# A change to a kernel

A Trainium2 kernel in Tile. Each change is traced through the code before it is run; then its result is given, and at the end why.

## The inputs

From the reference program:

~~~python
D_MODEL = 1024
BATCH = 1
SEQ = 512
DEPTH = 2
GRID_W = 64
CTX_LEN = 256
HEAD_DIM = 64
ATTN_W = D_MODEL // 2
N_Q_HEADS = ATTN_W // HEAD_DIM
N_KV_HEADS = max(1, N_Q_HEADS // 4)
GQA_GROUP = N_Q_HEADS // N_KV_HEADS
KV_W = N_KV_HEADS * HEAD_DIM
ROPE_AXIS_DIM = HEAD_DIM // 2
ROPE_THETA = 10000.0
Q_BLOCK = 128
FOURIER_W = D_MODEL // 4
FOURIER_GROUPS = 4
FOURIER_GROUP_DIM = FOURIER_W // FOURIER_GROUPS
HYENA_W = D_MODEL - ATTN_W - FOURIER_W
HYENA_BANDS = 16
HYENA_EMB = 1 + 2 * HYENA_BANDS
HYENA_FILTER_W = 64
HYENA_FAST_DECAY = 0.3
HYENA_SLOW_DECAY = 1.5
HYENA_TARGET = 1e-2
MIX_W = ATTN_W + FOURIER_W + HYENA_W
Q0 = 0
K0 = ATTN_W
V0 = K0 + KV_W
F0 = V0 + KV_W
H0 = F0 + FOURIER_W
IN_W = H0 + 3 * HYENA_W
D_FF = int(math.ceil(8 * D_MODEL / 3 / 128)) * 128
NORM_EPS = 1e-6
DEPTH_2 = 1
N_HEADS_DIL = D_MODEL // (2 * HEAD_DIM)
N_HEADS_NA = D_MODEL // (2 * HEAD_DIM)
WIDTH_DIL = N_HEADS_DIL * HEAD_DIM
WIDTH_NA = N_HEADS_NA * HEAD_DIM
NA_Q_ROWS = 4
def setup_inputs(seed=0):
    out = dict(first_inputs(seed))
    for name, value in second_inputs(seed + 1).items():
        if name != "x":
            out[name + "_2"] = value
    return out
def setup_inputs(seed=0):
    import zlib
    import numpy as np
    out = dict(_drawn_inputs(seed))
    spreads = {}
    factors = {'g_q': 8.0,
     'g_k': 8.0,
     'b_hy_conv': 7.871,
     'hy_b1': 2.955,
     'hy_fr1': 8.0,
     'hy_b2': 3.051,
     'hy_fr2': 8.0,
     'b_ffn_conv': 2.693,
     'g_out_dil_2': 3.976,
     'g_out_na_2': 4.962,
     'norm_ffn_g_2': 3.495,
     'b_group_2': 8.0,
     'b_router_2': 8.0,
     'norm_final_g_2': 2.915}
    for name, (base, spread) in spreads.items():
        noise = np.random.default_rng([zlib.crc32(name.encode()), seed]).standard_normal(out[name].shape)
        drawn = base * np.exp(spread * noise) if base else spread * noise
        out[name] = jnp.asarray(drawn.astype(out[name].dtype))
    for name, factor in factors.items():
        out[name] = (out[name] * factor).astype(out[name].dtype)
    return out
~~~

## The kernel

This version passes the check below. Parts that the changes do not touch are left out, as marked.

~~~python
import math
from collections import deque
from contextlib import contextmanager
import numpy as np
import concourse.bass as bass
import concourse.tile as tile
from concourse import mybir
F32 = mybir.dt.float32
F32R = mybir.dt.float32r
I32 = mybir.dt.int32
BF16 = mybir.dt.bfloat16
AF = mybir.ActivationFunctionType
# ... lines 13 to 33 left out
def consts():
# ... lines 35 to 44 left out
    for r in range(4):
        c_, s_ = trig(np.outer(4 * n128 + r, n128), 1024)
        hf.append(np.stack([c_, s_], 1))
        hi.append(np.stack([c_.T, s_.T], 1))
        c_, s_ = trig(np.outer(4 * n128 + r, n128), 512)
        tf.append(np.stack([s_, c_, -s_], 1))
# ... lines 51 to 68 left out
    for n in (512, 256):
# ... lines 70 to 77 left out
        zs.append(z[p])
        ds.append(dec[p].reshape(n // 128, 128, 256))
# ... lines 80 to 111 left out
class Vecs:
    def __init__(s):
        s.parts, s.off, s.n = [], {}, 0
    def add(s, name, a):
        a = np.asarray(a)
        if a.shape[0] < 128:
            a = np.concatenate([a, np.zeros((128 - a.shape[0],) + a.shape[1:], a.dtype)], 0)
        s.off[name] = (s.n, a.shape[1])
        s.parts.append(a)
        s.n += a.shape[1]
# ... lines 122 to 125 left out
def pack(I):
    I = {k: np.asarray(v) for k, v in I.items()}
# ... lines 128 to 158 left out
    for i in range(2):
        w = I["w_in"][i]
        win.append(np.concatenate([kchunk(w[:, 0:512], 512), kchunk(w[:, 512:768], 256), kchunk(w[:, 768:], 128)], 0))
# ... lines 162 to 201 left out
class FM:
    def __init__(s, K, nb, c=True, name="f"):
# ... lines 204 to 217 left out
    def part(s, p, kb, g):
        return s.xb(p, kb) if g == "x" else s.cb(p, kb)
    def mv(s, kb, g):
        return s.part(0, kb, g), s.part(1, kb, g)
# ... lines 222 to 225 left out
class Kern:
    def __init__(K, tc, A, off, out, dbg=None):
        K.tc, K.nc, K.A, K.off, K.out = tc, tc.nc, A, off, out
        K.dbg = dbg or {}
        K.n = 0
        K.bal = 0.0
        K.gate = None
        K.marks = []
    def pg(K, shape, dt, name):
        return K.pp.tile(shape, dt, tag="pg", name=name)
    def bank(K, shape, dt=F32, name="ps", tag="b"):
        return K.ps.tile(shape, dt, tag=tag, name=name, bufs=K.PS[tag])
    @contextmanager
    def psum(K, **tags):
        with K.tc.tile_pool(name="ps", bufs=1, space=PSUM, reuse_waits="tile") as K.ps:
            K.PS = tags
            yield
    def sm(K, shape, name, dt=F32, bufs=4):
        return K.sp.tile(shape, dt, tag=name, name=name, bufs=bufs)
    def t2(K, shape, name, dt=F32):
        return K.sq.tile(shape, dt, tag="t2", name=name, bufs=K.B_t2)
    def te(K, shape, name, dt=F32):
        return K.sq.tile(shape, dt, tag="te", name=name, bufs=K.B_te)
    def v(K, name, a=0, b=None):
        o, n = K.off[name]
        return K.cv[:, o + a:o + (n if b is None else b)]
    def phase(K, name):
        K.marks.append((name, K.nc.cur_bb.bb.instructions[-1].name))
# ... lines 254 to 260 left out
        K.lastmm = mm(out, st[1], mv[0], start=False, stop=stop)
    def wload(K, src, pg=None, off=None, pool=False):
        nc = K.nc
        raw = K.wp.tile([128, 1024], F32, tag="raw", name="raw", bufs=K.NRAW)
        if off is None:
            nc.sync.dma_start(raw, src)
        else:
            nc.gpsimd.indirect_dma_start(out=raw, out_offset=None, in_=src, in_offset=bass.IndirectOffsetOnAxis(ap=off, axis=0))
        if pg:
            hi, lo = pg([128, 1024], F32R, "whx"), pg([128, 1024], F32R, "wlx")
        else:
            hi = K.wp.tile([128, 1024], F32R, tag="whi", name="whi", bufs=K.NW)
            lo = K.wp.tile([128, 1024], F32R, tag="wlo", name="wlo", bufs=K.NW)
        nc.scalar.activation(hi, raw, AF.Copy)
        (nc.gpsimd if pool else nc.vector).tensor_tensor(lo, raw, hi.bitcast(F32), op=ALU.subtract)
# ... lines 276 to 279 left out
    def split(K, hi, lo, src, eng=None):
# ... lines 281 to 283 left out
    def rsqrt(K, v, n, mul, add, name="rs", bufs=4):
        nc = K.nc
        s = K.sm([128, n], name + "s", bufs=bufs)
        nc.vector.tensor_scalar(s, v, mul, add, op0=ALU.mult, op1=ALU.add)
# ... lines 288 to 293 left out
        K.cv = K.cp.tile([128, nv], F32, name="cv")
        nc.sync.dma_start(K.cv, A["cv"])
        K.ident = K.cp.tile([128, 128], F32, name="ident")
        nc.sync.dma_start(K.ident, A["ident"])
        K.identr = K.cp.tile([128, 128], F32R, name="identr")
        nc.vector.tensor_copy(K.identr, K.ident)
        K.nf = 0
        K.sgn = K.cp.tile([128, 19], F32, name="sgn")
        nc.sync.dma_start(K.sgn, A["sgn"])
        K.alt = K.cp.tile([128, 4, 4], F32R, name="alt")
        nc.vector.tensor_copy(K.alt.rearrange("p a b -> p (a b)"), K.sgn[:, 0:16])
        K.hyrn = [[None, None], [None, None]]
        K.hyk = [[None, None], [None, None]]
        K.hyq = [[None, None], [None, None]]
        K.cs = K.cp.tile([128, 8, 32], F32, name="cs")
# ... lines 309 to 311 left out
        K.mhalf = K.cp.tile([128, 16], F32, name="mhalf")
        nc.vector.memset(K.mhalf, -0.5)
        K.md = [[K.dp.tile([2, 1024], F32, name=f"md{i}{g}") if g in (2, 5) else None for g in range(6)] for i in range(2)]
        K.mc = [[None if g in (2, 5) else K.cp.tile([128, 8, 2], F32, name=f"mc{i}{g}") for g in range(6)] for i in range(2)]
        K.xd = K.dp.tile([768, 1024], F32, name="xd")
    def setup3(K):
        K.rope = K.cp.tile([128, 2, 4, 64], F32, name="rope")
# ... lines 319 to 323 left out
    def mod(K, i, groups, ahead=False, tag="m"):
        nc, A = K.nc, K.A
        for g in groups:
            ps = K.bank([128, 256], name="mps", tag=tag)
            for k in range(8):
                w = K.rm.tile([128, 1024], F32, tag="rawm", name="wm", bufs=K.NRM) if ahead else K.pg([128, 1024], F32, "wm")
                d = nc.sync.dma_start(w, A["wmod"][i, k * 128:k * 128 + 128, g * 1024:g * 1024 + 1024])
                if ahead:
# ... lines 332 to 362 left out
        K.nc.scalar.activation(junk, src, AF.Square, accum_out=ss)
    def to_h(K, xs, tb0, h, cols, dst=None):
# ... lines 365 to 370 left out
        for j, x in enumerate(xs):
            t = dst[j] if dst else K.pg([128, 1024], F32, "xn")
            nc.vector.tensor_scalar(t, x, r[:, j:j + 1], None, op0=ALU.mult)
            xn.append(t)
# ... lines 375 to 377 left out
        for kp in range(4):
            ps = K.bank([128, 2, 256], name="tps", tag="T")
            for q in range(2):
# ... lines 381 to 388 left out
                if B is None:
# ... lines 390 to 400 left out
    def gated(K, ins, gate=None):
        gate = gate or K.gate
        if gate is not None:
# ... lines 404 to 406 left out
    def ldr(K, shape, name, src, pg=None):
# ... lines 408 to 419 left out
    def butterfly(K, X, sg, names, pg=None):
        A, B = X
        pg = pg or K.pg
        Va = pg([128, 2, 2, 256], F32, names + "a")
        Vb = pg([128, 2, 2, 256], F32, names + "b")
        add, sub = ALU.add, ALU.subtract
# ... lines 426 to 433 left out
    def sums(K, P, names, pg=None):
        out = []
        for j in range(2):
# ... lines 437 to 439 left out
            out.append(t)
# ... lines 441 to 446 left out
        nc.vector.tensor_scalar(a, ps, b, fr, op0=ALU.add, op1=ALU.mult)
# ... lines 448 to 457 left out
    def whi(K, shape, dt, name):
        return K.wp.tile(shape, dt, tag="whi", name=name, bufs=K.NW)
    def wlo(K, shape, dt, name):
        return K.wp.tile(shape, dt, tag="wlo", name=name, bufs=K.NW)
    def filters(K):
# ... lines 463 to 472 left out
        for g in range(2):
            dec.append(K.pg([128, 1024], F32, f"dec{g}").rearrange("p (a b) -> p a b", a=4))
# ... lines 475 to 477 left out
        for p in range(2):
            nc.scalar.activation(hn[:, p, :, 0], hf[p][:, :, 1].bitcast(F32), AF.Copy, scale=-1.0)
            hf.append(hn[:, p])
        yield
        h2 = []
        for g in range(2):
# ... lines 484 to 489 left out
            h1 = K.t2([128, 512], "hh1")
            K.sin(h1[:m, :n], p1[:m, :n], K.v("hy_b1")[:m], K.v("hy_fr1")[:m])
            yield
# ... lines 493 to 496 left out
            h2.append(K.t2([128, 512], "hh2"))
            K.sin(h2[g][:m, :n], p2[:m, :n], K.v("hy_b2")[:m], K.v("hy_fr2")[:m])
            yield
        for i, g in ((0, 0), (0, 1), (1, 0)):
            r = slice(64 * i, 64 * i + 64)
            yield from K.filter(i, g, h2[g][r], w3[r], dec[g], hf)
    def filter(K, i, g, h2, w3, dec, hf):
# ... lines 504 to 508 left out
        for b in range(nb):
# ... lines 510 to 516 left out
            ab = K.t2([128, 2, 256], "hab")
# ... lines 518 to 526 left out
            kts.append(kt)
            yield
        for b in range(nb):
# ... lines 530 to 539 left out
            Fs.append(f)
            yield
        ae = K.te([128, 512], "altr")[:nb]
        nc.scalar.activation(ae, alt, AF.Copy)
        fin = K.bank([128, 24], name="fin")
        al, asum = fin[:, 0:16].rearrange("p (q c b) -> p c q b", q=2, c=2), fin[:, 16:18]
# ... lines 546 to 554 left out
        K.hyrn[i][g] = rn
# ... lines 556 to 559 left out
        K.hyq[i][g] = e
# ... lines 561 to 575 left out
        K.hyk[i][g] = kd
        for j, t in enumerate(V):
            nc.sync.dma_start(kd[j], t.rearrange("p a b c -> p (a b c)"))
        yield
    def dwconv(K, dst, ps, w, n):
        nc = K.nc
        nc.scalar.activation(dst, ps, AF.Identity, scale=w[1], bias=w[3])
        nc.vector.scalar_tensor_tensor(dst[:, 1:n], ps[:, 0:n - 1], w[0], dst[:, 1:n], op0=ALU.mult, op1=ALU.add)
        nc.vector.scalar_tensor_tensor(dst[:, 0:n - 1], ps[:, 1:n], w[2], dst[:, 0:n - 1], op0=ALU.mult, op1=ALU.add)
    def fm_prod(K, h, w, g, tag="b"):
        n = 512 if g == "x" else 256
        ps = K.bank([128, n], name="fps", tag=tag)
# ... lines 588 to 590 left out
    def mixer_in(K, i, pair, h, last):
# ... lines 592 to 595 left out
        T1 = K.t2([128, 2, 4, 64], "rt1")
        T2 = K.t2([128, 2, 4, 64], "rt2")
# ... lines 598 to 612 left out
        for p in range(3):
            pair(p)
            run(4)
            for tb in (2 * p, 2 * p + 1):
                if tb in tbs:
# ... lines 618 to 623 left out
                    side.extend(st[1:])
        wkv = [K.wk(K.wload(A["win"][i, 4 + j]), 256) for j in range(2)]
        kr = [K.te([128, 4, 2, 64], "krx"), K.te([128, 4, 2, 64], "krc")]
        for tb in range(6):
# ... lines 628 to 640 left out
            if tb == 3:
                side.extend(K.k_steps(i, q, kr[0], 0, T1, T2))
            if tb == 5:
                side.extend(K.k_steps(i, q, kr[1], 1, T1, T2))
        K.fd = K.dp.tile([6, 128, 1024], F32, name=f"fd{i}")
# ... lines 646 to 676 left out
        K.gate = K.lastmm
# ... lines 678 to 682 left out
        T, H = shape
# ... lines 684 to 691 left out
    def q_steps(K, i, q, ps, tb, T1, T2):
# ... lines 693 to 703 left out
        def s2():
            if tb < 4:
                z = K.t2([128, 1, 8, 64], "qz")
# ... lines 707 to 712 left out
        def s3():
            c0 = (tb % 4) * 128
            for hq in range(2):
                t = K.t2([128, 4, 2, 64], "qt", F32R)
# ... lines 717 to 728 left out
    def k_steps(K, i, q, x, c, T1, T2):
        nc = K.nc
        T = 2 if c else 4
# ... lines 732 to 739 left out
        def s2():
            if not c:
                z = K.t2([128, 4, 2, 64], "kz")
# ... lines 743 to 750 left out
        def s3(tb):
            t = K.t2([128, 2, 2, 2, 64], "kt", F32R)
# ... lines 753 to 788 left out
    def attn_unit(K, q, main, extra, vmain, vextra, dst, f32=False):
# ... lines 790 to 793 left out
        for j in range(2):
# ... lines 795 to 799 left out
            if bias is None:
# ... lines 801 to 805 left out
            E.append(e)
            sp.append(s)
# ... lines 808 to 818 left out
        for j in range(2):
            nc.scalar.activation(E[j], sp[j], AF.Exp, bias=nm[:, j:j + 1], scale=1.0 if main[j][3] is None else -1.0,
# ... lines 821 to 868 left out
        for b in range(nb):
            js = [j for j in range(2) if main[j][4] <= b < main[j][4] + main[j][0] // 128]
            c = slice(js[0] * 128, js[-1] * 128 + 128)
            for t in (hi, lo):
                mm.append((po[:, c], vmain[b], t[:, b, c], len(js)))
        if extra:
            for b in range(2):
                for p in range(2):
                    mm.append((po, vextra[b], xl[:, p, b], 2))
# ... lines 878 to 880 left out
        t = K.t2([64, 256], "pvl")
# ... lines 882 to 890 left out
    def attention(K, i, q, mixA, last):
# ... lines 892 to 894 left out
        def out(hi, lo):
            def dst(a, b):
                if b is None:
                    K.split(hi, lo, a)
                    return
                f = K.t2([128, 128], "pvf")
# ... lines 901 to 905 left out
        for qb in range(4 if last else 6):
            for hp in range(4):
# ... lines 908 to 917 left out
                yield
    def fourier(K, i, out, last, pg, t2):
# ... lines 920 to 923 left out
        wf = t2([128, 2, 256], "wf")
# ... lines 925 to 935 left out
        yield
        for g in (["x"] if last else ["x", "c"]):
            nb = 4 if g == "x" else 2
            ab = []
            for r in range(nb):
# ... lines 941 to 947 left out
                ab.append((tl[0][:, r % 2], tl[1][:, r % 2]))
                if r % 2:
                    yield
            for ob in range(2):
                P = {}
                for r0 in range(0, nb, 2):
# ... lines 954 to 963 left out
                    yield
                y = t2([128, 512], "foy")
                if g == "x":
                    e = t2([128, 2, 256], "foe")
                    nc.scalar.activation(e[:, 0, 0:128], P[2][:, 0:128], AF.Copy)
                    nc.scalar.activation(e[:, 1], P[3], AF.Copy)
                    ac = t2([128, 2, 256], "foac")
# ... lines 971 to 976 left out
                else:
                    m = 2.0 ** 0.5
                    y = y[:, 0:256]
                    e = t2([128, 128], "foe")
# ... lines 981 to 983 left out
                K.split(out.part(0, ob, g), out.part(1, ob, g), y)
                yield
    def hyena(K, i, out, last, pg, t2):
# ... lines 987 to 989 left out
        for gi, g in enumerate(["x"] if last else ["x", "c"]):
# ... lines 991 to 1002 left out
            for j in range(nb // 2):
                t = pg([128, 2, 2, 256], F32, f"kt{j}")
                K.gated(nc.sync.dma_start(t.rearrange("p a b c -> p (a b c)"), K.hyk[i][gi][j]))
                kt.append(t)
            ut = [pg([128, 4, 256], F32R, f"ut{z}") for z in range(2)]
            for r in range(nb):
# ... lines 1009 to 1012 left out
                if r % 2:
                    yield
            Sm = []
            for j in range(nb // 2):
                t = pg([128, 2, 2, 256], F32, f"us{j}")
                e = t2([128, 2, 256], "hue")
# ... lines 1019 to 1027 left out
                Sm.append(t)
                yield
            V = K.butterfly(Sm, 1, "uv", pg) if nb == 4 else Sm
            yield
            for v, k in zip(V, kt):
                m = pg([128, 2, 2, 256], F32, "um")
                for j in range(2):
# ... lines 1035 to 1038 left out
                    yield
# ... lines 1040 to 1051 left out
            yield
            for cb in range(2):
# ... lines 1054 to 1066 left out
                t = t2([128, 512], "hyt")[:, :n]
# ... lines 1068 to 1073 left out
                for r in range(nb):
# ... lines 1075 to 1085 left out
                    if r % 2:
                        yield
                nc.vector.tensor_tensor(t, t, x0[:, cb, 0:n], op=ALU.mult)
                K.split(out.part(0, cb, g), out.part(1, cb, g), t)
                yield
# ... lines 1091 to 1094 left out
    def down(K, y, tbs, items, first, tag="b"):
        nc = K.nc
        n = len(items)
        for tb in tbs:
# ... lines 1099 to 1113 left out
        xs = {}
        for tb in tbs:
# ... lines 1116 to 1118 left out
    def pair(K, i, w, p, y, xs, h, G, cols, last=False):
        nc = K.nc
        tb = (2 * p, 2 * p + 1)
# ... lines 1122 to 1135 left out
        K.to_h([xs[t] for t in tb], tb[0], h, cols, ys)
    def grows(K, i, w, last):
        return [K.mrow(i, 5 if w else 2, tb) for tb in ((0,) if last else (0, 4))]
    def ffn(K, i, pair, h, y, last, tail, filler):
# ... lines 1140 to 1144 left out
        def flush(pend):
            items = []
            for act, j0 in pend:
                for b in range(2):
                    w = K.wload(A["wdown"][i, j0 + b])
                    items.append(((lambda tb, act=act, b=b: act.st(b, tb)), w))
# ... lines 1151 to 1153 left out
        for j in range(NFF):
# ... lines 1155 to 1170 left out
            for g in gs:
                n = 512 if g == "x" else 256
                t = []
                for s in range(2):
# ... lines 1175 to 1177 left out
                    t.append(c)
                nc.scalar.activation(t[0], t[0], AF.Silu)
                nc.gpsimd.tensor_tensor(t[1], t[0], t[1], op=ALU.mult)
                K.split(act.part(0, j % 2, g), act.part(1, j % 2, g), t[1])
            if j % 2 == 1:
# ... lines 1183 to 1185 left out
                pend.append((act, j - 1))
        K.gate = K.lastmm
# ... lines 1188 to 1192 left out
    def layer(K, i):
        nc, A = K.nc, K.A
        last = i == 1
        K.share = 0.5 if last else 0.3
# ... lines 1197 to 1200 left out
        def wpool():
            return tc.tile_pool(name="wp", bufs=1)
        with wpool() as K.wp:
# ... lines 1204 to 1231 left out
            if i == 0:
                yd = K.dp.tile([6, 128, 1024], F32, name="yd")
                with K.psum(S=3, T=2, o=1, m=1, b=1):
# ... lines 1235 to 1237 left out
                    def outA(tb, hf):
                        def f():
                            if hf == 0:
                                K.ya = K.wp.tile([128, 1024], F32, tag="raw", name="ya", bufs=K.NRAW)
# ... lines 1242 to 1249 left out
                    for n, _ in enumerate(K.attention(i, q, mixA, last)):
                        if n % 4 < 2 and side:
                            side.popleft()()
                        if n % 4 == 3:
                            side.extend([outA(n // 4, hf) for hf in range(2)])
# ... lines 1255 to 1262 left out
        if i == 1:
            with tc.tile_pool(name="fx", bufs=1) as fx:
# ... lines 1265 to 1268 left out
                def side():
                    yield from K.fourier(i, mixF, last, fpg, ft2)
                    K.phase(f"hy{i}")
                    yield from K.hyena(i, mixH, last, fpg, ft2)
# ... lines 1273 to 1276 left out
        with wpool() as K.wp:
            if i == 0:
                with K.psum(b=7, m=1):
                    K.phase(f"hy{i}")
                    K.drive(K.fourier(i, mixF, last, K.pg, K.t2), K.hyena(i, mixH, last, K.pg, K.t2), 1)
# ... lines 1282 to 1306 left out
        K.xs = K.xload(tbs, i == 0)
        K.G = K.grows(i, 0, i == 1)
        K.down(y, tbs, [((lambda tb, b=b: (mixF if b < 2 else mixH).st(b % 2, tb)), ws[b]) for b in range(4)], False)
    def second(K, h):
        nc, A = K.nc, K.A
        y, xs, G = K.y, K.xs, K.G
        K.mf = [K.pg([128, 2, 512], F32, f"mf{b}") for b in range(4)]
        K.acc = [K.t2([128, 512], f"acc{b}") for b in range(2)]
        mix = FM(K, 8, False, "mix2")
        with K.psum(S=3, T=2, o=1, b=2):
# ... lines 1317 to 1319 left out
            for p in range(2):
                K.pair(1, 1, p, y, xs, h, G, (K.v("gm2"), None), True)
                for kb in (2 * p, 2 * p + 1):
# ... lines 1323 to 1325 left out
                    V.append(K.vsplit(ps))
# ... lines 1327 to 1332 left out
            for n in range(8):
                K.phase(f"head{n}")
                side = deque(K.head_steps(n + 1, h, T)) if n < 7 else deque()
                if n == 3:
                    vf = []
                    side.extend([(lambda j=j: K.vna(j, h, vf)) for j in range(4)])
                if n == 6:
                    side.extend([(lambda b=b: K.mix_split(mix, b)) for b in range(4)])
                if n == 7:
                    K.w2raw = []
                    for k in range(4):
                        t = K.pg([128, 1024], F32, "w2raw")
                        nc.sync.dma_start(t, A["wout2"][4 + k])
                        K.w2raw.append(t)
                    ro = K.branch_norm(0)
                    xs = {}
                    for half in range(2):
# ... lines 1350 to 1355 left out
                        side.extend([(lambda tb=tb, out=out: out(tb)) for tb in range(4)])
                        if half == 0:
                            side.extend([(lambda b=b: K.mix_split(mix, b)) for b in range(4, 7)])
# ... lines 1359 to 1361 left out
                if n == 3:
                    V = []
                    for kb in range(4):
# ... lines 1365 to 1367 left out
                        V.append(K.vsplit(ps))
# ... lines 1369 to 1371 left out
        ps = K.bank([128, 4], name="oss")
        for tb in range(4):
# ... lines 1374 to 1394 left out
    def vna(K, j, h, vf):
        w = K.wk(K.wload(K.A["win2"][20 + j]), 128)
        ps = K.fm_prod(h, w, "x")
# ... lines 1398 to 1401 left out
        vf.append(t)
# ... lines 1403 to 1406 left out
        K.nc.scalar.activation(hi, f, AF.Copy, scale=gain)
        K.nc.vector.scalar_tensor_tensor(lo, f, gain, hi.bitcast(F32), op0=ALU.mult, op1=ALU.subtract)
    def head_steps(K, n, h, T):
        nc, A = K.nc, K.A
        br, hp = divmod(n, 4)
        T[n] = [None] * 4
        def qk(s):
# ... lines 1414 to 1416 left out
            lo = K.px([128, 2, 512], F32R, "s2l") if s else K.t2([128, 512], "qlo", F32R)
# ... lines 1418 to 1433 left out
        def bias():
            bt = []
            for hh in range(2):
# ... lines 1437 to 1442 left out
                bt.append(b)
            T[n][3] = bt
        return [lambda: qk(0), lambda: qk(1), bias]
    def heads(K, n, T, V, side):
# ... lines 1447 to 1449 left out
        fb = K.mf[n // 2][:, n % 2]
        acc = K.acc[br]
        for qp in range(2):
            def tokv(ap):
                return K.perm(ap)[:, 32 * qp:32 * qp + 32, :] if br else ap[:, qp * 256:qp * 256 + 256]
            def locv(ap):
                return K.loc(ap) if br else ap
            for hh in range(2):
                main = []
                k0 = 0
                for j in range(2):
                    qb = 2 * qp + j
                    if br == 0:
                        m, kb, o = 512, 0, 384 - qb * 128
                    else:
                        m, kb, o = ((256, 0, 384), (384, 0, 0), (384, 1, 0), (256, 2, 640))[qb]
                        k0 = qp
                    main.append((m, KH[:, hh, kb * 128:kb * 128 + m], KL[:, hh, kb * 128:kb * 128 + m], bt[hh][:, o:o + m], kb - k0))
                nb = 4 if br == 0 else 3
                vst = [V[k0 + b][:, 2 * hp + hh].rearrange("p a b -> p (a b)") for b in range(nb)]
                def dst(a, b, hh=hh):
                    r = slice(64 * hh, 64 * hh + 64)
                    nc.vector.tensor_tensor(tokv(fb[r]), locv(a), locv(b), op=ALU.add)
                K.attn_unit([Q[:, hh, (2 * qp + j) * 128:(2 * qp + j) * 128 + 128] for j in range(2)], main, None, vst, None, dst)
                if side:
                    side.popleft()()
            f = tokv(fb)
            if hp == 0:
                nc.gpsimd.tensor_tensor(tokv(acc), f, f, op=ALU.mult)
            else:
                sq = K.t2([128, 256], "pvs")
                nc.gpsimd.tensor_tensor(locv(sq), f, f, op=ALU.mult)
                nc.gpsimd.tensor_tensor(tokv(acc), tokv(acc), locv(sq), op=ALU.add)
    def second_tail(K, mix, xs):
        nc, A = K.nc, K.A
        mo = K.pg([128, 512], F32, "moec")
        nc.sync.dma_start(mo, A["moec"])
        wr = K.pg([128, 8, 20], F32, "wrt")
        nc.sync.dma_start(wr.rearrange("p k n -> p (k n)"), A["wrt"])
        nc.gpsimd.tensor_tensor(wr, wr, K.v("gf2").unsqueeze(2).to_broadcast([128, 8, 20]), op=ALU.mult)
        K.eqm = K.rp.tile([128, 256], BF16, name="eqm")
        nc.scalar.activation(K.eqm, mo[:, 128:384], AF.Copy)
        lg = K.rp.tile([128, 4, 20], F32, name="rlg")
        G = K.row(A["grow"][1:2], "gfin")
        gf = K.row(A["grow"][0:1], "gf2")
        xnd = K.dp.tile([512, 1024], F32, name="xnd")
        K.yb = [K.dp.tile([n * 128 + 1, 1024], F32, name=f"yb{n}") for n in (17, 4)]
        z = K.pg([1, 1024], F32, "zrow")
        nc.gpsimd.memset(z, 0.0)
        for n, y in zip((17, 4), K.yb):
            nc.scalar.dma_start(y[n * 128:n * 128 + 1, :], z)
        lt = K.bank([128, 4, 20], name="rtp", tag="r")
        K.phase("wout2")
        ws = [K.wconv(t, False) for t in K.w2raw]
        ro = K.branch_norm(1)
        K.wstream(5)
        for tb in range(4):
            K.out2(xs[tb], mix, 4, tb, ws, ro[:, tb:tb + 1])
            K.route_in(xs[tb], tb, gf, xnd, wr, lt, lg)
        K.phase('route')
        K.wstream(K.WDEPTH)
        idx, wrow, pos, tl, sl, wsl, nov = K.route(lg, mo)
        K.phase('moe')
        K.wrow = wrow
        fin = K.order[-2:]
        S = K.pg([128, 2, 4, 128], F32R, "fS")
        T = {}
        def scatter_from():
            io = mo[:, 0:128]
            for z, j in enumerate(fin):
                m, u = K.rp.tile([128, 2, 4], F32, name=f"fm{z}"), K.rp.tile([128, 4], F32, name=f"fu{z}")
                nc.vector.tensor_scalar(m, tl, float(j), None, op0=ALU.is_equal)
                t = K.rp.tile([128, 2, 4], F32, name=f"ft{z}")
                nc.vector.scalar_tensor_tensor(t, sl, 1.0, m, op0=ALU.add, op1=ALU.mult)
                nc.vector.tensor_tensor(u, t[:, 0], t[:, 1], op=ALU.add)
                nc.vector.tensor_scalar(u, u, 1.0, None, op0=ALU.subtract)
                o = K.pg([128, 4, 128], F32, "fo")
                nc.vector.tensor_tensor(o, io.unsqueeze(1).to_broadcast([128, 4, 128]), u.unsqueeze(2).to_broadcast([128, 4, 128]),
                                        op=ALU.is_equal)
                ps = K.bank([128, 4, 128], name="fsp", tag="T")
# ... lines 1530 to 1583 stand in the diff
                nc.vector.scalar_tensor_tensor(xs[tb], xs[tb], r, G, op0=ALU.mult, op1=ALU.mult)
            nc.sync.dma_start(K.out[tb * 128:tb * 128 + 128, :], xs[tb])
    def route_in(K, x, tb, gf, xnd, wr, lt, lg):
        nc = K.nc
        xt = K.pg([128, 8, 128], F32, "xt")
        for h in range(2):
            ps = K.bank([128, 4, 128], name="rxt", tag="T")
            for k in range(4):
                nc.tensor.transpose(ps[:, k], x[:, (4 * h + k) * 128:(4 * h + k) * 128 + 128], K.ident)
            K.ev(xt[:, 4 * h:4 * h + 4], ps)
        for k in range(8):
            nc.tensor.matmul(lt[:, tb], xt[:, k], wr[:, k], start=(k == 0), stop=(k == 7))
        ss = K.sm([128, 1], "mss")
        K.sumsq(x, ss)
        r = K.rsqrt(ss, 1, 1.0 / D, EPS, "mr")
        nc.vector.scalar_tensor_tensor(lg[:, tb], lt[:, tb], r, K.v("bgr"), op0=ALU.mult, op1=ALU.add)
        xn = K.pg([128, 1024], F32, "xn")
        nc.vector.scalar_tensor_tensor(xn, x, r, gf, op0=ALU.mult, op1=ALU.mult)
        nc.sync.dma_start(xnd[tb * 128:tb * 128 + 128, :], xn)
    def route(K, lg, mo):
        nc = K.nc
        tt, ts, stt = nc.vector.tensor_tensor, nc.vector.tensor_scalar, nc.vector.scalar_tensor_tensor
        red = nc.vector.tensor_reduce
        def sm(shape, name, dt=F32):
            return K.rp.tile([128] + shape, dt, name=name)
        io, e16, r15, tok, dsc, wc = mo[:, 0:128], mo[:, 384:400], mo[:, 400:416], mo[:, 416:420], mo[:, 420:424], mo[:, 424:466]
        dv = dsc.unsqueeze(1).to_broadcast([128, 4, 4])
        def first_max(v, name):
            m, o, t = sm([4], name + "m"), sm([4, 4], name + "o"), sm([4], name + "t")
            red(m, v, axis=AX.X, op=ALU.max)
            tt(o, v, m.unsqueeze(2).to_broadcast([128, 4, 4]), op=ALU.is_equal)
            tt(o, o, dv, op=ALU.mult)
            red(t, o, axis=AX.X, op=ALU.max)
            tt(o, o, t.unsqueeze(2).to_broadcast([128, 4, 4]), op=ALU.is_equal)
            return m, o
        gm, go = first_max(lg[:, :, 0:4], "rg")
        ge, gw = sm([4, 4], "rge"), sm([4], "rgw")
        tt(ge, lg[:, :, 0:4], gm.unsqueeze(2).to_broadcast([128, 4, 4]), op=ALU.subtract)
        nc.scalar.activation(ge, ge, AF.Exp)
        tmp = sm([4, 4, 4], "rtmp")
        tt(tmp, lg[:, :, 4:20].rearrange("p t (g e) -> p t e g", g=4), go.unsqueeze(2).to_broadcast([128, 4, 4, 4]), op=ALU.mult)
        el = sm([4, 4], "rel")
        red(el, tmp, axis=AX.X, op=ALU.add)
        m1, o1 = first_max(el, "ra")
        e2 = sm([4, 4], "re2")
        stt(e2, o1, -1e30, el, op0=ALU.mult, op1=ALU.add)
        m2, o2 = first_max(e2, "rb")
        OH = sm([2, 4, 4, 4], "roh")
        for c, o in enumerate((o1, o2)):
            tt(OH[:, c], o.unsqueeze(2).to_broadcast([128, 4, 4, 4]), go.unsqueeze(3).to_broadcast([128, 4, 4, 4]), op=ALU.mult)
        OH = OH.rearrange("p c t g e -> p c (t g e)")
        M = sm([64], "rM", BF16)
        tt(M, OH[:, 0], OH[:, 1], op=ALU.add)
        R = K.bank([128, 96], name="rank", tag="r2")
        tri, one = K.eqm[:, 0:128], K.eqm[:, 128:256]
        nc.tensor.matmul(R[:, 0:64], tri, M, start=True, stop=False)
        for b in (1, 2, 3):
            nc.tensor.matmul(R[:, 16 * b:64], one, M[:, 0:64 - 16 * b], start=False, stop=b == 3)
        for b in range(4):
            nc.tensor.matmul(R[:, 64:80], one, M[:, 16 * b:16 * b + 16], start=b == 0, stop=b == 3)
        rk, n = R[:, 0:64], R[:, 64:80]
        o = sm([32], "ro")
        nc.vector.memset(o[:, 0:16], 0.0)
        ov = o[:, 16:32]
        ts(ov, n, 128.0, None, op0=ALU.is_gt)
        stt(ov, n, 256.0, ov, op0=ALU.is_gt, op1=ALU.add)
        stt(ov, n, 384.0, ov, op0=ALU.is_gt, op1=ALU.add)
        a = o
        for j, d in enumerate((1, 2, 4, 8)):
            b = sm([32], f"rp{j}")
            nc.vector.memset(b[:, 0:16], 0.0)
            tt(b[:, 16:32], a[:, 16:32], a[:, 16 - d:32 - d], op=ALU.add)
            a = b
        inc = a[:, 16:32]
        pre = a[:, 15:31]
        nov = sm([1], "rnov", I32)
        nc.vector.tensor_copy(nov, inc[:, 15:16])
        g, hi = sm([64], "rg1"), sm([64], "rhi")
        ts(g, rk, 128.0, None, op0=ALU.is_ge)
        stt(hi, rk, 256.0, g, op0=ALU.is_ge, op1=ALU.add)
# ... lines 1664 to 1685 left out
        pi = K.bank([128, 24], name="ridx", tag="r2")
        for j in range(8):
            nc.tensor.matmul(pi, B[:, j], At[:, j // 4, j % 4], start=(j == 0), stop=(j == 7))
        idx = sm([24], "ridx", I32)
        nc.vector.tensor_copy(idx, pi)
        j7 = io[:, 0:7].unsqueeze(2).to_broadcast([128, 7, 16])
        u, w = sm([7, 16], "ru"), sm([7, 16], "rw7")
        tt(u, j7, pre.unsqueeze(1).to_broadcast([128, 7, 16]), op=ALU.is_ge)
        tt(w, j7, inc.unsqueeze(1).to_broadcast([128, 7, 16]), op=ALU.is_lt)
        tt(u, u, w, op=ALU.mult)
        tt(u, u, e16.unsqueeze(1).to_broadcast([128, 7, 16]), op=ALU.mult)
        ex = sm([7], "rex")
        red(ex, u, axis=AX.X, op=ALU.add)
        wrow = sm([7, 6], "rwr", I32)
        stt(wrow, ex.unsqueeze(2).to_broadcast([128, 7, 6]), 768.0, wc.rearrange("p (j c) -> p j c", c=6), op0=ALU.mult, op1=ALU.add)
        red(gw, ge, axis=AX.X, op=ALU.add)
        nc.vector.reciprocal(gw, gw)
        W = sm([2, 4], "rw")
        dd, s = sm([4], "rdd"), sm([4], "rs1")
        tt(dd, m2, m1, op=ALU.subtract)
        nc.scalar.activation(dd, dd, AF.Exp)
        ts(s, dd, 1.0, None, op0=ALU.add)
        nc.vector.reciprocal(s, s)
        tt(W[:, 0], s, gw, op=ALU.mult)
        tt(W[:, 1], W[:, 0], dd, op=ALU.mult)
        aw = K.t2([128, 2, 4, 24], "raw_")
        for c in range(2):
            tt(aw[:, c], ae[c], W[:, c].unsqueeze(2).to_broadcast([128, 4, 24]), op=ALU.mult)
        ap = K.t2([128, 2, 2, 4, 24], "rap", F32R)
        K.split(ap[:, 0], ap[:, 1], aw)
        pw = K.bank([128, 24], name="rwsl", tag="r")
        for j in range(16):
            nc.tensor.matmul(pw, B[:, j % 8], ap[:, j // 8, j % 8 // 4, j % 4], start=(j == 0), stop=(j == 15))
        wsl = sm([24], "rwsl")
        nc.vector.tensor_copy(wsl, pw)
        p, u, m = sm([2, 4], "rpp"), sm([2, 4], "rpu"), sm([2, 2, 4], "rpm")
        Z = (17 * 128.0, 4 * 128.0)
        stt(p, tl, 128.0, sl, op0=ALU.mult, op1=ALU.add)
        ts(u, tl, 15.5, None, op0=ALU.is_gt)
        stt(u, tl, 18.5, u, op0=ALU.is_lt, op1=ALU.mult)
        stt(m[:, 0], tl, 13.5, u, op0=ALU.is_lt, op1=ALU.add)
        ts(m[:, 1], tl, 18.5, None, op0=ALU.is_gt)
        pi2 = sm([2, 2, 4], "rpos", I32)
        stt(u, u, -256.0, p, op0=ALU.mult, op1=ALU.add)
        for z, (q, d) in enumerate(((u, 0.0), (p, 19 * 128.0))):
            stt(m[:, z], q, Z[z] + d, m[:, z], op0=ALU.subtract, op1=ALU.mult)
            ts(pi2[:, z], m[:, z], Z[z], None, op0=ALU.add)
        return idx, wrow, (pi2[:, 0], pi2[:, 1]), tl, sl, wsl, nov
    def wraw(K, j, c):
        nc, A = K.nc, K.A
        K.nraw += 1
        if K.nraw % 2 == 0 or j >= 19:
            raw = K.wp.tile([128, 1024], F32, tag="raw", name="raw", bufs=K.NRAW)
        else:
            raw = K.pg([128, 1024], F32, "rawp")
        if j < 16:
            nc.sync.dma_start(raw, A["wexp"][(6 * j + c) * 128:(6 * j + c + 1) * 128, :])
        else:
            nc.gpsimd.indirect_dma_start(out=raw, out_offset=None, in_=A["wexp"],
                                         in_offset=bass.IndirectOffsetOnAxis(ap=K.wrow[:, j - 16, c:c + 1], axis=0))
        return raw
    def wstream(K, depth):
        while len(K.wq) < depth and K.wn < 19 * 6:
            j, c = K.order[K.wn // 6], K.wn % 6
            K.wq.append((c, j, K.wraw(j, c)))
            K.wn += 1
    def wconv(K, raw, pool, pg=False):
        nc = K.nc
        if pg:
            hi, lo = K.pg([128, 1024], F32R, "whx"), K.pg([128, 1024], F32R, "wlx")
        else:
            hi = K.wp.tile([128, 1024], F32R, tag="whi", name="whi", bufs=K.NW)
            lo = K.wp.tile([128, 1024], F32R, tag="wlo", name="wlo", bufs=K.NW)
        nc.scalar.activation(hi, raw, AF.Copy)
        (nc.gpsimd if pool else nc.vector).tensor_tensor(lo, raw, hi.bitcast(F32), op=ALU.subtract)
        return hi, lo
    def wnext(K, j, cs):
        out = []
        for c in cs:
            c_, j_, raw = K.wq.popleft()
            assert (c_, j_) == (c, j)
# ... lines 1767 to 1784 stand in the diff
                    nc.tensor.transpose(ps[:, k], x[:, (4 * h + k) * 128:(4 * h + k) * 128 + 128], K.ident)
                K.split(t[0][:, 4 * h:4 * h + 4], t[1][:, 4 * h:4 * h + 4], ps)
            return t
        def up(j, t, w):
# ... lines 1789 to 1795 stand in the diff
        def act(a):
            pt = K.bank([128, 2, 128], name="mat", tag="T")
            for k in range(2):
                nc.tensor.transpose(pt[:, k], a[:, k * 128:k * 128 + 128], K.ident)
            s = K.t2([128, 2, 2, 128], "mas", F32R)
            K.split(s[:, 0], s[:, 1], pt)
            return s
        def down(j, s, w):
# ... lines 1804 to 1810 stand in the diff
                for k in range(2):
                    K.mm3(ps, (s[:, 0, k], s[:, 1, k]), (w[k][0][:, c], w[k][1][:, c]), k == 0, k == 1)
                if j in fin:
                    K.split(y[0][:, c], y[1][:, c], ps)
                else:
                    K.ev(y[:, c], ps)
            if j not in fin:
                z, r = (0, j - 2 * (j > 15)) if j < 19 else (1, j - 19)
                nc.scalar.dma_start(K.yb[z][r * 128:r * 128 + 128, :], y)
        tiles = list(tiles)
        xs = deque(load(j) for j in tiles[:2])
        t = rows(xs.popleft())
        prev = None
        for i, j in enumerate(tiles):
            if i + 2 < len(tiles):
                xs.append(load(tiles[i + 2]))
            w = [K.wk(v, 512) for v in weights(j, range(4))]
            a = up(j, t, w)
            if xs:
                t = rows(xs.popleft())
            if prev:
                down(*prev)
            prev = (j, act(a), weights(j, (4, 5)))
            if mid and i == 4:
                mid()
        if rest:
            rest()
        down(*prev)
    def px(K, shape, dt, name):
        return K.wp.tile(shape, dt, tag="px", name=name, bufs=K.NPX)
    def build(K):
        tc = K.tc
        K.NRAW, K.NW, K.NRM, K.B_t2, K.B_te = 4, 4, 2, 8, 6
        NP = 26
        with tc.tile_pool(name="cp", bufs=1) as K.cp, tc.tile_pool(name="sp", bufs=1) as K.sp, \
             tc.tile_pool(name="pp", bufs=NP) as K.pp, tc.tile_pool(name="dp", bufs=1, space=DRAM) as K.dp:
            K.setup()
            with tc.tile_pool(name="sq", bufs=1) as K.sq:
                with tc.tile_pool(name="rm", bufs=1) as K.rm:
                    K.layer(0)
                K.layer(1)
                with tc.tile_pool(name="wp2", bufs=1) as K.wp:
                    K.NRAW, K.NW, K.NPX = 2, 2, 8
                    mix, xs = K.second(FM(K, 8, False, "h"))
            with tc.tile_pool(name="wp3", bufs=1) as K.wp, tc.tile_pool(name="sq2", bufs=1) as K.sq, tc.tile_pool(name="rp", bufs=1) as K.rp, K.psum(b=2, T=2, g=2, r=1, r2=1):
                K.NRAW, K.NW, K.B_t2 = 9, 4, 4
                K.nraw, K.wn, K.wq, K.wrow, K.WDEPTH = 0, 0, deque(), None, 18
                K.order = list(range(10)) + [16, 17, 18] + list(range(10, 16))
                K.second_tail(mix, xs)
def kernel(**inputs):
    import concourse.bacc as bacc
    from concourse.bass_utils import run_bass_kernel_spmd
    A, off = pack(inputs)
    nc = bacc.Bacc("TRN2", target_bir_lowering=False, num_devices=1)
    arrays, aps = {}, {}
    for k, a in A.items():
        arrays["in_" + k] = a
        aps[k] = nc.dram_tensor("in_" + k, a.shape, mybir.dt.from_np(a.dtype), kind="ExternalInput").ap()
    out = nc.dram_tensor("out", (L, D), F32, kind="ExternalOutput").ap()
    with tile.TileContext(nc, schedule_with_timeline_sim=True) as tc:
        Kern(tc, aps, off, out).build()
    r = run_bass_kernel_spmd(nc, [arrays], core_ids=[0])
    return r.results[0]["out"].reshape(1, L, D)
~~~

## The check

Each version is built for the chip and then run in the instruction-level simulator with its race detector on. The run must end, and the outputs must be finite and agree with the reference within bounds. A version can fail by a data race, a semaphore race, a deadlock, NaN or inf, wrong values, a read of memory that it has not written, or a refusal by the build. The simulator fills memory that was never written with NaN and refuses most reads of bytes that still belong to an earlier tile. Tile gives a tile its slot at its first write; tiles of one tag take their slots in the order in which the code first writes them, while other ready work may be reordered; a deadlock over slots is found when the kernel is built.

## Change 1, to the kernel above

~~~diff
--- before.py
+++ after.py
@@ -1530,54 +1530,41 @@
                 for b in range(4):
                     nc.tensor.transpose(ps[:, b], o[:, b], K.ident)
                 K.ev(S[:, z], ps)
-        def gather(z, ahead):
-            def add(t, tb):
-                (nc.gpsimd if ahead and tb == 3 else nc.vector).tensor_tensor(xs[tb], xs[tb], t, op=ALU.add)
-            ts = []
+        def gather(z):
             for tb in range(4):
                 for c in range(2):
-                    if ahead:
-                        t = K.pg([128, 1024], F32, "yg")
-                    else:
-                        t = K.wp.tile([128, 1024], F32, tag="raw", name="raw", bufs=K.NRAW)
+                    t = K.page(19 * z, "yg")
                     nc.gpsimd.indirect_dma_start(out=t, out_offset=None, in_=K.yb[z],
                                                  in_offset=bass.IndirectOffsetOnAxis(ap=pos[z][:, c, tb:tb + 1], axis=0))
-                    if ahead:
-                        ts.append((t, tb))
-                    else:
-                        add(t, tb)
-            for t in ts:
-                add(*t)
+                    yield t, tb, c
+        def add(t, tb, c):
+            (nc.gpsimd if c else nc.vector).tensor_tensor(xs[tb], xs[tb], t, op=ALU.add)
         def part(ps, tb, h, z):
             for p in range(2):
                 nc.tensor.matmul(ps, S[:, z, tb], T[z][p][:, h * 512:h * 512 + 512], start=(z == 0 and p == 0), stop=(z == 1 and p == 1))
-        def rest():
-            gather(0, True)
-            for tb in range(2):
-                for h in range(2):
-                    K.early[tb, h] = K.bank([128, 512], name="fsc", tag="Tg"[h])
-                    part(K.early[tb, h], tb, h, 0)
-        K.early = {}
-        K.moe(K.order, xnd, idx, wsl, K.wnext, fin, T, scatter_from, rest)
+        ts = []
+        K.moe(K.order, xnd, idx, wsl, K.wnext, fin, T, scatter_from, lambda: ts.extend(gather(0)))
+        rv = nc.values_load(nov[0:1, 0:1], min_val=0, max_val=7)
+        with K.tc.If(rv > 3):
+            for j in range(19, 23):
+                K.moe([j], xnd, idx, wsl)
+            for t in gather(1):
+                add(*t)
         for tb in range(4):
+            for t in ts[2 * tb:2 * tb + 2]:
+                add(*t)
             for h in range(2):
-                ps = K.early.get((tb, h))
-                if ps is None:
-                    ps = K.bank([128, 512], name="fsc")
-                    part(ps, tb, h, 0)
+                ps = K.bank([128, 512], name="fsc", tag=("T", "g", "b", "T")[tb])
+                part(ps, tb, h, 0)
                 part(ps, tb, h, 1)
                 c = slice(h * 512, h * 512 + 512)
                 nc.vector.tensor_tensor(xs[tb][:, c], xs[tb][:, c], ps, op=ALU.add)
-        rv = nc.values_load(nov[0:1, 0:1], min_val=0, max_val=7)
-        with K.tc.If(rv > 3):
-            K.moe(range(19, 23), xnd, idx, wsl)
-            gather(1, False)
         K.phase('final')
         for tb in range(4):
             ss = K.sm([128, 1], "fss")
             K.sumsq(xs[tb], ss)
             r = K.rsqrt(ss, 1, 1.0 / D, EPS, "fr")
-            if tb < 3:
+            if tb < 0:
                 nc.gpsimd.tensor_tensor(xs[tb], xs[tb], G, op=ALU.mult)
                 nc.scalar.activation(xs[tb], xs[tb], AF.Copy, scale=r)
             else:
@@ -1767,18 +1754,22 @@
             out.append(K.wconv(raw, j < 16 and c == (2 if j == K.order[-1] else 2 + 3 * (c > 3)), c > 3))
             K.wstream(K.WDEPTH)
         return out
+    def page(K, j, name, dt=F32):
+        if j < 19:
+            return K.pg([128, 1024], dt, name)
+        return K.wp.tile([128, 1024], dt, tag="raw", name=name, bufs=K.NRAW)
     def moe(K, tiles, xnd, idx, wsl, weights=None, fin=(), T=None, mid=None, rest=None):
         nc, A = K.nc, K.A
         if not weights:
             def weights(j, cs):
                 return [K.wconv(K.wraw(j, c), False) for c in cs]
         def load(j):
-            x = K.pg([128, 1024], F32, "xg")
+            x = K.page(j, "xg")
             nc.gpsimd.indirect_dma_start(out=x, out_offset=None, in_=xnd,
                                          in_offset=bass.IndirectOffsetOnAxis(ap=idx[:, j:j + 1], axis=0))
             return x
         def rows(x):
-            t = [K.pg([128, 8, 128], F32R, f"xgt{p}") for p in range(2)]
+            t = [K.page(tiles[0], f"xgt{p}", F32R).rearrange("p (k n) -> p k n", n=128) for p in range(2)]
             for h in range(2):
                 ps = K.bank([128, 4, 128], name="xgp", tag="T")
                 for k in range(4):
@@ -1789,7 +1780,7 @@
             ps = K.bank([128, 512], name="gups", tag="g")
             for k in range(8):
                 K.mm3(ps, (t[0][:, k], t[1][:, k]), (w[k // 2][0][:, k % 2], w[k // 2][1][:, k % 2]), k == 0, k == 7)
-            a = K.t2([128, 256], "ma")
+            a = K.t2([128, 256], "ma") if j < 19 else K.page(j, "ma")[:, 0:256]
             nc.scalar.activation(a, ps[:, 0:256], AF.Silu)
             nc.vector.scalar_tensor_tensor(a, a, wsl[:, j:j + 1], ps[:, 256:512], op0=ALU.mult, op1=ALU.mult)
             return a
@@ -1804,7 +1795,7 @@
             if j in fin:
                 T[fin.index(j)] = y = [K.pg([128, 1024], F32R, f"yf{p}") for p in range(2)]
             else:
-                y = K.pg([128, 1024], F32, "yt")
+                y = K.page(j, "yt")
             for h in range(2):
                 c = slice(h * 512, h * 512 + 512)
                 ps = K.bank([128, 512], name="mdps", tag="b")
~~~

### Trace

1. Hunks in order.
   - `gather` becomes a generator. It takes its page from `K.page(19 * z, "yg")` (tag `pg` for z=0, tag `raw` for z=1) and yields `t, tb, c`.
   - `add` goes to gpsimd when `c` is 1, else to vector.
   - `rest` becomes `ts.extend(gather(0))`, and the early fsc banks are gone.
   - The `If` moves ahead of the final scatter, and its `moe` runs one tile per call.
   - The `ts` adds and all `part` matmuls follow the `If`, on PSUM tags `T,g,b,T`.
   - `tb < 0` puts all final scaling on vector.
   - `page` is new, and xg, xgt, ma and yt use it for j >= 19.

2. Names and Python. `tiles` is rebound by `tiles = list(tiles)` before `rows` runs, so `tiles[0]` is 0 for `K.order` and 19..22 inside the `If`. For `moe([19])`, `xs` holds one load, `t = rows(xs.popleft())` empties it, `if i + 2 < len(tiles)` is 2 < 1, false, and `if xs:` is false. `prev` is set once, and `down(*prev)` after the loop writes row block 0 of `K.yb[1]`. `mid`, `rest` and `fin` take their defaults, and `j in ()` is false, so `T` is never touched. The printed uses of `K.early` are all removed. `page` returns a 1024-wide tile; `rearrange("p (k n) -> p k n", n=128)` gives [128, 8, 128], the shape `rows` had, and `[:, 0:256]` gives the shape of `ma`.

3. Is the `raw` tag deep enough inside the `If`? `NRAW` is 9. For j=19 the first writes come in this order: xg (1), xgt0 (2), xgt1 (3), four raw weights (4 to 7), ma (8), raw weights 4 and 5 (9, 10), yt (11). The tenth needs a free slot. xg's last reader is the transposes in `rows`, before the weights in code order, and each raw is finished by its own `wconv`. At weight 5 the live set need not hold xgt, since xgt ends with the matmuls of `up`. For j=20, xg is the twelfth and waits only on earlier readers. Every release comes from work written before the request.

4. `whi` and `wlo` hold four each. Weights 0 to 3 fill them, `up` reads them, then weights 4 and 5 need two. `weights(j, (4, 5))` is called after `up` has issued its matmuls, so those slots come free. For j=20, weight 2 reuses slots still held by weights 4 and 5 of j=19 at worst, and `down` for 19 is already written, because each `moe([j])` ends with `down`. No cycle.

5. Do the eight `yg` pages, now held past `down` of tile 15 and the `If`, exhaust the 26 `pg` slots? The old code also had eight at once but added them before `down(*prev)`. At `rest`, the printed live pages are S (1), `T[0]` (2), the whx/wlx pairs of tile 15's weights 4 and 5 (4) and `yg` (8); `down` adds two `yf` pages, giving 17. The pages for `xs` (4) and `G` come from unprinted lines; counting them as `pg` gives 22. `mo` is last read in `scatter_from` at i=4 and `wr` in `route_in`, so neither is pending on later work. Tiles 14 and 15's xgt pages end with `up`. Inside the `If` nothing takes `pg`: xg, xgt, ma, yt, the raws (`j >= 19`) and `gather(1)` all use `raw`, and `mas` uses t2. After the `If` no printed line requests `pg`. 22 fits 26.

6. Does `gather(0)` read rows that are not written yet? When `rest` runs, `prev` is tile 15. The order is 0..9, 16..18, 10..15, with `fin` equal to 14 and 15. Every non-fin tile below 19 has had its `down`: 13's was issued in the iteration of tile 15's predecessor, and 14's wrote `T[0]`. So 17 row blocks of `yb[0]` are written, plus the zero row at 17*128 through `nc.scalar.dma_start`. The DRAM tile dependency is tracked as for the old `gather(0, True)`. `lambda: ts.extend(gather(0))` drains the generator at that point, so the DMAs are issued there, not lazily.

7. `gather(1)` is lazy: each trip issues one DMA into a `raw` page and then `add(*t)`. Eight pages in nine slots, each released by its add. The `yb[1]` rows were stored by the four `down` calls just before, in the same block, and its zero row earlier. Should the branch be skipped, `xs` simply keeps its value, as before.

8. Addends. `ts` is in the order (0,0),(0,1),(1,0)...; `ts[2*tb:2*tb+2]` is exactly tb's pair. Every top-k contribution is added once: z=0, z=1 under the branch, and the fin tiles by matmul. Only the fp32 summing order changes, which moves rounding only. The gpsimd add has both inputs in SBUF, so the Trainium skill's PSUM page, which bars GpSimd from PSUM, is not offended; the add from `ps` stays on vector. Vector and gpsimd both update `xs[tb]`; Tile tracks that write after write with semaphores.

9. Scatter PSUM. Tags T, g and b have two bufs each, one 2 KiB bank per [128, 512] F32 tile. tb=0 takes both T banks, tb=1 both g, tb=2 both b, and tb=3 takes T again after tb=0's vector adds. Each bank sees four matmuls: z=0,p=0 with `start`, then z=0,p=1, z=1,p=0 and z=1,p=1 with `stop`. By the PSUM page the first clears the written bits of its bank, and no other group is open in that bank. The earlier tenants (`mdps`, `gups`, `mat` and `xgp` among them) are all read before this in code.

10. Could work after the `If` see stale banks or S/T pages? `S` is written at i=4, `T[1]` in `down(15)` before the `If`, and both stay live until the last `part`. Banks used inside the branch are then reused outside it, which is new for PE; before, only vector, scalar and gpsimd work on `xs` crossed that boundary. Tile schedules the block as one unit and emits every semaphore, and `xs` already carried dependencies over it.

11. dtypes. xgt in a `raw` slot is F32R, 4 KiB per partition, the same size as the F32 raw tiles, so the tag's space does not grow. `K.split` writes it in full before the matmuls read it. ma in `raw` is written by Silu over 0:256, and only that range is read. No unwritten part of a page is read.

12. `tb < 0` is never true, so each row block takes `xs * r * G` on vector, the form used before for tb=3: same values, slower at most.

13. Weighing: no step leaves a fault. The riskiest new access is the long-held `ts` pages beside `yf` in `pg`, closed by moving the `If`'s pages to `raw` through `page` and by the count in step 5, whose open part is the unprinted source of `xs` and `G`. Second is bank reuse over the `If`, resting on Tile's tracking. The forecast is a pass.

Verdict before the run: it passes the check (chance of passing: 82 in 100).

### Result

The version passed the check.

## Why change 1 passed

A near version deadlocked:

~~~text
DeadlockException: Deadlock detected!
Tile ma_20754 (needed by I-20668, BassTileConditionalBlock from kernel.py::1556) is waiting for a slot of tag 't2' of pool 'sq2' (bufs=4); only 1 of that tag's slots is held (by mas_20643), but this control-flow block can't start until as many are free as its body uses.
If the tiles on a line above must be live at the same time, raise bufs= for their tag or give some of them another tag.
  line 1874, in kernel: with tile.TileContext(nc, schedule_with_timeline_sim=True) as tc:
~~~

From that version to this one (the hunks that bear on the fault; 2 others are left out):

~~~diff
--- before.py
+++ after.py
@@ -1531,43 +1531,30 @@
                     nc.tensor.transpose(ps[:, b], o[:, b], K.ident)
                 K.ev(S[:, z], ps)
-        def gather(z, ahead):
-            def add(t, tb, c):
-                (nc.gpsimd if ahead and c == 1 else nc.vector).tensor_tensor(xs[tb], xs[tb], t, op=ALU.add)
-            ts = []
+        def gather(z):
             for tb in range(4):
                 for c in range(2):
-                    if ahead:
-                        t = K.pg([128, 1024], F32, "yg")
-                    else:
-                        t = K.wp.tile([128, 1024], F32, tag="raw", name="raw", bufs=K.NRAW)
+                    t = K.page(19 * z, "yg")
                     nc.gpsimd.indirect_dma_start(out=t, out_offset=None, in_=K.yb[z],
                                                  in_offset=bass.IndirectOffsetOnAxis(ap=pos[z][:, c, tb:tb + 1], axis=0))
-                    if ahead:
-                        ts.append((t, tb, c))
-                    else:
-                        add(t, tb, c)
-            for t in ts:
-                add(*t)
+                    yield t, tb, c
+        def add(t, tb, c):
+            (nc.gpsimd if c else nc.vector).tensor_tensor(xs[tb], xs[tb], t, op=ALU.add)
         def part(ps, tb, h, z):
             for p in range(2):
                 nc.tensor.matmul(ps, S[:, z, tb], T[z][p][:, h * 512:h * 512 + 512], start=(z == 0 and p == 0), stop=(z == 1 and p == 1))
-        def rest():
-            rv = nc.values_load(nov[0:1, 0:1], min_val=0, max_val=7)
-            with K.tc.If(rv > 3):
-                K.moe(range(19, 23), xnd, idx, wsl)
-                gather(1, False)
-            gather(0, True)
-            for tb in range(2):
-                for h in range(2):
-                    K.early[tb, h] = K.bank([128, 512], name="fsc", tag="Tg"[h])
-                    part(K.early[tb, h], tb, h, 0)
-        K.early = {}
-        K.moe(K.order, xnd, idx, wsl, K.wnext, fin, T, scatter_from, rest)
+        ts = []
+        K.moe(K.order, xnd, idx, wsl, K.wnext, fin, T, scatter_from, lambda: ts.extend(gather(0)))
+        rv = nc.values_load(nov[0:1, 0:1], min_val=0, max_val=7)
+        with K.tc.If(rv > 3):
+            for j in range(19, 23):
+                K.moe([j], xnd, idx, wsl)
+            for t in gather(1):
+                add(*t)
         for tb in range(4):
+            for t in ts[2 * tb:2 * tb + 2]:
+                add(*t)
             for h in range(2):
-                ps = K.early.get((tb, h))
-                if ps is None:
-                    ps = K.bank([128, 512], name="fsc", tag="b" if tb == 2 else ("r", "r2")[h])
-                    part(ps, tb, h, 0)
+                ps = K.bank([128, 512], name="fsc", tag=("T", "g", "b", "T")[tb])
+                part(ps, tb, h, 0)
                 part(ps, tb, h, 1)
                 c = slice(h * 512, h * 512 + 512)
@@ -1794,5 +1781,5 @@
             for k in range(8):
                 K.mm3(ps, (t[0][:, k], t[1][:, k]), (w[k // 2][0][:, k % 2], w[k // 2][1][:, k % 2]), k == 0, k == 7)
-            a = K.t2([128, 256], "ma")
+            a = K.t2([128, 256], "ma") if j < 19 else K.page(j, "ma")[:, 0:256]
             nc.scalar.activation(a, ps[:, 0:256], AF.Silu)
             nc.vector.scalar_tensor_tensor(a, a, wsl[:, j:j + 1], ps[:, 256:512], op0=ALU.mult, op1=ALU.mult)
~~~

The easiest place to break is the `If` block's demand for slots. The near version's message states the rule: a control-flow block "can't start until as many are free as its body uses".

There the `If` stood inside `rest()`, and `moe` calls `rest()` before its final `down(*prev)`. The body ran four tiles, each taking an `ma` and a `mas` from `t2` (bufs=4), so all four slots had to be free. One was held by `mas_20643`; by the printed order of `moe` that is tile 15's `act(a)` in `prev`, the only `mas` with a reader still to come. Its reader, `down(*prev)`, is written after the block and first writes banks of tag `b`, as the block's own `down` calls do; tiles of one tag take their slots in code order, so neither could go first.

Here the callback is only `lambda: ts.extend(gather(0))`. The `If` follows the return of `K.moe(K.order, ...)`, so `down(*prev)` for tile 15 precedes it and releases that `mas`. This placement is the protection. The kernel before the change also kept both `ma` and `mas` in `t2`, and passed with its `If` after `moe`.

The `ma` line, `if j < 19 else K.page(j, "ma")[:, 0:256]`, lowers the number of `t2` tiles written in the body. Four `mas` tiles are still written in the body, so alone it would likely not be enough (not run).

The scatter banks are likewise requested only after the block. The eight `yg` pages held across it are `pg` slots, and the body's pages come from `raw`.

On a chip. No chip run of this version is shown, and a pass in the simulator leaves that open.

The trace in hindsight. No printed step argued the deciding rule. Steps 3 and 5 came nearest, yet step 3 treats slots tile by tile and step 5 weighs the whole block for `pg` alone; the `t2` demand of the whole block against a held `mas` was never counted. The pass was forecast on incomplete grounds.

Step 10 is false: "only vector, scalar and gpsimd work on `xs` crossed that boundary". `nc.sync.dma_start(K.out[...], xs[tb])` followed the `If` too. Step 12's "same values" is too strong: for tb 0 to 2 the product was `xs * G` and then times `r`, and is now `xs * r` and then times `G`, which can round differently.

The recounts hold: eleven `raw` requests per tile against nine slots, 17 `pg` pages and 22 with `xs` and `G`, 17 row blocks, and four matmuls per bank.

Step 5's source of `xs` and `G` rested on left-out lines. The pass settles that the slots suffice, and that bank reuse after the `If` is accepted in the simulator on the path that was run.

To carry over. When a Tile `If` block is moved, count for each tag the slots its whole body uses, and check that the other tiles of that tag, still held at its start by a reader written after the block, leave that many slots.
